# A change to a kernel

A Trainium2 kernel in raw Bass. Each change is traced through the code before it is run; then its result is given, and at the end why.

## The inputs

From the reference program:

~~~python
D_MODEL = 1024
BATCH = 1
SEQ = 256
DEPTH = 1
N_ATTN_HEADS = 8
HEAD_DIM = 64
D_ATTN = N_ATTN_HEADS * HEAD_DIM
ROT_DIM = HEAD_DIM // 4
ROPE_THETA = 500000.0
MOBA_BLOCK = 256
MOBA_TOPK = 3
MOBA_Q_CHUNK = 32
N_SSM_HEADS = 16
SSM_HEAD_DIM = 64
D_SSM = N_SSM_HEADS * SSM_HEAD_DIM
SSM_GROUPS = 2
SSM_HEADS_PER_GROUP = N_SSM_HEADS // SSM_GROUPS
D_STATE = 128
CONV_K = 4
SSD_CHUNK = 256
D_CONV = D_SSM + 2 * SSM_GROUPS * D_STATE
DT_MIN = 0.001
DT_MAX = 0.1
D_MIX = D_ATTN + D_SSM
D_IN_PROJ = 3 * D_ATTN + D_SSM + D_CONV + N_SSM_HEADS
SPLIT_POINTS = (D_ATTN, 2 * D_ATTN, 3 * D_ATTN, 3 * D_ATTN + D_SSM, 3 * D_ATTN + D_SSM + D_CONV)
D_FF = 2816
FFN_RESIDUAL_WEIGHT = 0.5
EPS = 1e-6
kernel_name = "hymba_moba_ssd_macaron_layer"
_drawn_inputs = setup_inputs
def setup_inputs(seed: int = 0) -> dict:
    key = jax.random.key(seed)
    ks = jax.random.split(key, 20)
    f32 = jnp.float32
    def normal(k, shape, scale):
        return jax.random.normal(k, shape, f32) * scale
    def gain(k, shape):
        return 1.0 + 0.02 * jax.random.normal(k, shape, f32)
    dt_init = jnp.exp(jax.random.uniform(ks[9], (DEPTH, N_SSM_HEADS), f32,
                                         math.log(DT_MIN), math.log(DT_MAX)))
    return {
        "x": normal(ks[0], (BATCH, SEQ, D_MODEL), 1.0),
        "ffn1_norm": gain(ks[1], (DEPTH, D_MODEL)),
        "ffn1_w1": normal(ks[2], (DEPTH, D_MODEL, D_FF), D_MODEL ** -0.5),
        "ffn1_w3": normal(ks[3], (DEPTH, D_MODEL, D_FF), D_MODEL ** -0.5),
        "ffn1_w2": normal(ks[4], (DEPTH, D_FF, D_MODEL), D_FF ** -0.5),
        "mix_norm": gain(ks[5], (DEPTH, D_MODEL)),
        "w_in": normal(ks[6], (DEPTH, D_MODEL, D_IN_PROJ), D_MODEL ** -0.5),
        "conv_w": normal(ks[7], (DEPTH, CONV_K, D_CONV), CONV_K ** -0.5),
        "conv_b": normal(ks[8], (DEPTH, D_CONV), 0.01),
        "dt_bias": dt_init + jnp.log(-jnp.expm1(-dt_init)),
        "A_log": jnp.log(jax.random.uniform(ks[10], (DEPTH, N_SSM_HEADS), f32, 1.0, 16.0)),
        "D_skip": 1.0 + 0.1 * jax.random.normal(ks[11], (DEPTH, N_SSM_HEADS), f32),
        "attn_out_norm": gain(ks[12], (DEPTH, D_ATTN)),
        "ssd_out_norm": gain(ks[13], (DEPTH, D_SSM)),
        "w_out": normal(ks[14], (DEPTH, D_MIX, D_MODEL), D_MIX ** -0.5),
        "ffn2_norm": gain(ks[15], (DEPTH, D_MODEL)),
        "ffn2_w1": normal(ks[16], (DEPTH, D_MODEL, D_FF), D_MODEL ** -0.5),
        "ffn2_w3": normal(ks[17], (DEPTH, D_MODEL, D_FF), D_MODEL ** -0.5),
        "ffn2_w2": normal(ks[18], (DEPTH, D_FF, D_MODEL), D_FF ** -0.5),
        "final_norm": gain(ks[19], (D_MODEL,)),
    }
def setup_inputs(seed=0):
    import zlib
    import numpy as np
    out = dict(_drawn_inputs(seed))
    spreads = {}
    factors = {'ffn1_norm': 4.797,
     'conv_b': 7.336,
     'attn_out_norm': 6.924,
     'ssd_out_norm': 4.88,
     'ffn2_norm': 8.0,
     'final_norm': 2.846}
    for name, (base, spread) in spreads.items():
        noise = np.random.default_rng([zlib.crc32(name.encode()), seed]).standard_normal(out[name].shape)
        drawn = base * np.exp(spread * noise) if base else spread * noise
        out[name] = jnp.asarray(drawn.astype(out[name].dtype))
    for name, factor in factors.items():
        out[name] = (out[name] * factor).astype(out[name].dtype)
    return out
~~~

## The kernel

This version passes the check below. Parts that the changes do not touch are left out, as marked.

~~~python
from contextlib import ExitStack
import numpy as np
import concourse.bass as bass
from concourse import mybir
P = 128
SEQ, D, F = 256, 1024, 2816
TT = SEQ // P
KD = D // P
HEADS, HD, ROT = 8, 64, 16
D_ATTN = HEADS * HD
SH, SP_, GROUPS = 16, 64, 2
D_SSM = SH * SP_
N_STATE, TAPS = 128, 4
D_CONV = D_SSM + 2 * GROUPS * N_STATE
D_IN = 3 * D_ATTN + D_SSM + D_CONV + SH
D_MIX = D_ATTN + D_SSM
# ... lines 17 to 44 left out
C_ID, C_TRI, C_COS, C_SIN, C_SEL, C_AHEAD, C_END = 0, 128, 384, 416, 448, 464, 720
LEAST = -3.0e38
DT_ROWS = 3 * SH
def mix_row(r):
    return {0: 4, 1: 8, 2: 0}[r // 4] + r % 4
def shape_constants():
# ... lines 51 to 60 left out
    for r in range(SH):
        c[[r, 2 * SH + r], C_SEL + r] = 1.0
    return c
def build(nc, x_in, w1s, w3s, w2s, norms, w_in, conv_w, conv_b, dt_bias, A_log, D_skip,
# ... lines 65 to 67 left out
    with ExitStack() as ctx:
        def sb(name, shape, dtype=f32):
            return ctx.enter_context(nc.sbuf_tensor(name, shape, dtype))
        def sem(name):
            return ctx.enter_context(nc.semaphore(name))
# ... lines 73 to 78 left out
        normed = sb("normed", [P, TT, D_MIX])
# ... lines 80 to 82 left out
        small = sb("small", [P, 2, SH])
        conv_rows = sb("conv_rows", [(TAPS + 1) * CT, P])
        conv_p = sb("conv_p", [P, TAPS + 1, CT])
        wdt = sb("wdt", [P, KD, SH])
        wdt_parts = sb("wdt_parts", [P, KD, DT_ROWS], f32r)
        sumsq = sb("sumsq", [P, 2, 10])
        mean_sq = sb("mean_sq", [P, 10])
# ... lines 90 to 95 stand in the diff
        gu_lo = sb("gu_lo", [P, 2, SEQ], f32r)
        bias_col = sb("bias_col", [DT_ROWS, 1])
        dtT = sb("dtT", [DT_ROWS, SEQ])
        conv_acc = sb("conv_acc", [P, 4, SEQ])
        silu_g = conv_acc[:, 0, :]
        x_tok = sb("x_tok", [P, TT, D_SSM])
        z_silu = sb("z_silu", [P, TT, D_SSM])
        dts = sb("dts", [P, 8, TT, SH])
        csT = sb("csT", [SH, SEQ])
        cs_heads = nc.dram_tensor("cs_heads", (SH, SEQ), f32, kind="Internal").ap()
        cb = sb("cb", [P, GROUPS, 384])
        decay = sb("decay", [P, 2, 384])
        mix_m = sb("mix_m", [P, 2, 384])
        cs_rows = mix_m[:, 0, 0:TT * P].rearrange("p (t c) -> p t c", t=TT)
        tok_rows = sb("tok_rows", [P, 3, TT, D_ATTN])
        q_tok, k_tok, v_tok = (tok_rows[:, j, :, :] for j in range(3))
        gu = q_tok[:, 0, :].rearrange("p (j l) -> p j l", j=2)
        rot_t = v_tok[:, 0, 0:SEQ].rearrange("p (t h r) -> p t h r", t=TT, h=HEADS)
# ... lines 114 to 119 stand in the diff
        asum_lo = sb("asum_lo", [P, 4, P], f32r)
        sb("mixer_rest", [P, 1024])
        w2_sum = x_tok[:, :, :].rearrange("p t d -> p (t d)").rearrange("p (b c) -> p b c", b=4)
        asum = q_tok[:, 1, :].rearrange("p (b c) -> p b c", b=4)
        raw_odd = tok_rows[:, 1:3, :, :].rearrange("p j t d -> p (j t d)")
        probs = decay
        probsT = xbc[:, :, :].rearrange("p c l -> p (c l)").rearrange("p (h l) -> p h l", h=HEADS)
        row_max = sb("row_max", [P, HEADS, TT])
        row_bias = sb("row_bias", [P, HEADS, TT])
        row_sum = sb("row_sum", [P, TT, HEADS])
# ... lines 130 to 135 stand in the diff
        cos_t = cst[:, C_COS:C_COS + TT * ROT].rearrange("p (t r) -> p t r", t=TT)
        sin_t = cst[:, C_SIN:C_SIN + TT * ROT].rearrange("p (t r) -> p t r", t=TT)
        ahead = cst[:, C_AHEAD:C_AHEAD + SEQ]
# ... lines 139 to 221 left out
        cs_tok_ready = sem("cs_tok_ready")
        csT_done = sem("csT_done")
        csT_ready = sem("csT_ready")
        cs_stored = sem("cs_stored")
        cs_loaded = [sem(f"cs_loaded{j}") for j in range(4)]
# ... lines 227 to 229 left out
        cb_done = sem("cb_done")
        cb_ready = sem("cb_ready")
# ... lines 232 to 243 stand in the diff
        qkT_done = sem("qkT_done")
        qkT_ready = sem("qkT_ready")
# ... lines 246 to 253 left out
        def cs_row(h):
            if h < 8:
                return norm_w[:, h // 4, (h % 4) * SEQ:(h % 4 + 1) * SEQ]
            t, c = h % 4 // 2, h % 2 * SEQ
            return normed[:, t, c:c + SEQ] if h < 12 else z_silu[:, t, 512 + c:512 + c + SEQ]
# ... lines 259 to 312 left out
        def _(sp):
            def load_x(t, c):
                cols = slice(c * 512, (c + 1) * 512)
                sp.dma_start(x[:, t, cols], x_in[t * P:(t + 1) * P, cols]).then_inc(x_loaded[2 * t + c], 16)
# ... lines 317 to 369 left out
            for t, c in ((0, 0), (0, 1), (1, 0)):
                sp.wait_ge(scaled_right if c else scaled_left, 6 + t + 1)
                cols = slice(c * 512, (c + 1) * 512)
                sp.dma_start(out[t * P:(t + 1) * P, cols], normed[:, t, cols]).then_inc(out_stored, 16)
            sp.wait_ge(out_stored, 16 * 2 * TT)
        @block.gpsimd
        def _(pool):
# ... lines 377 to 385 left out
            def left_mean(n, t):
                r = 2 * (n % 2) + t
                pool.wait_ge(sq_ready, sq_count(n, t) + 1)
                pool.tensor_scalar(mean_sq[:, r:r + 1], sumsq[:, 0, r:r + 1], EPS, None, ALU.add).then_inc(left_mean_ready, 1)
            def mean_power(n, t):
                r = 2 * (n % 2) + t
                pool.wait_ge(mean_ready, 2 * n + t + 1)
                pool.tensor_tensor(rstd[:, r:r + 1], row_mean[:, r:r + 1], minus_half[:, :], ALU.pow).then_inc(rstd_ready, 1)
# ... lines 394 to 396 left out
            def weigh_first():
# ... lines 398 to 400 left out
                pool.tensor_tensor(normed[:, 0, left], x[:, 0, left], norm_w[:, 1, left], ALU.mult).then_inc(out_weighed, 1)
            def scale_weighed():
# ... lines 403 to 405 left out
                pool.tensor_scalar(left, left, rstd[:, 2:3], None, ALU.mult).then_inc(scaled_left, 1)
            def mix_rstd(col, order):
# ... lines 408 to 410 left out
                pool.tensor_tensor(rstd[:, col:col + 1], m, minus_half[:, :], ALU.pow).then_inc(rstd_ready, 1)
            def rotate(tok):
                v = tok[:, :, :].rearrange("p t (h d) -> p t h d", h=HEADS)
                for t in range(TT):
                    r = v[:, t, :, 0:ROT]
                    sn = sin_t[:, t, :].unsqueeze(1).to_broadcast([P, HEADS, ROT])
                    cs = cos_t[:, t, :].unsqueeze(1).to_broadcast([P, HEADS, ROT])
# ... lines 418 to 421 left out
                    pool.tensor_tensor(r, r, rot_t[:, t, :, :], ALU.add).then_inc(rotated, 1)
            def softplus():
# ... lines 424 to 435 left out
                step(pool.tensor_scalar(w, dt, -1.0, None, ALU.mult))
                pool.tensor_tensor(w, w, dts[:, 3, 0, :].unsqueeze(1).to_broadcast([P, TT, SH]),
                                   ALU.mult).then_inc(a_ready, 1)
            def fold(n):
                for j, (t, c, part) in enumerate(((0, 0, T4), (0, 1, T1), (1, 1, T3), (1, 0, T3))):
# ... lines 441 to 446 left out
                    xs = x[:, t, c * 512:(c + 1) * 512]
                    pool.tensor_tensor(xs, w2_sum[:, part, :], xs, ALU.add).then_inc(folded, 1)
            def params_loads():
                pool.dma_start(wdt[:, :, :], w_in[:, D_IN - SH:D_IN].rearrange("(k p) f -> p k f", p=P)).then_inc(params_loaded, 16)
                pool.dma_start(conv_rows[0:TAPS * CT, :], conv_w.rearrange("k (c p) -> (k c) p", p=P)).then_inc(params_loaded, 16)
                pool.dma_start(conv_rows[TAPS * CT:, :], conv_b.rearrange("(c p) -> c p", p=P)).then_inc(params_loaded, 16)
                for j, v in enumerate((D_skip, A_log)):
                    pool.dma_start(small[:, j, :], v.partition_broadcast(P)).then_inc(params_loaded, 16)
                pool.dma_start(bias_col[0:SH, :], dt_bias.rearrange("(h a) -> h a", a=1)).then_inc(params_loaded, 16)
                pool.dma_start(norm_w[:, 1, :], norms[1].partition_broadcast(P)).then_inc(norm_loaded[1], 16)
                pool.dma_start(mix_w[:, 0:D_ATTN], attn_norm.partition_broadcast(P)).then_inc(mix_w_loaded, 16)
                pool.dma_start(mix_w[:, D_ATTN:], ssd_norm.partition_broadcast(P)).then_inc(mix_w_loaded, 16)
            def cb_mask():
                for g in range(GROUPS):
                    pool.wait_ge(cb_ready, g + 1)
                    own = cb[:, g, :].rearrange("p (j c) -> p j c", c=P)[:, 0:3:2, :]
                    pool.tensor_tensor(own, own, tri[:, 0:P].unsqueeze(1).to_broadcast([P, 2, P]), ALU.mult).then_inc(cb_masked, 1)
            def cs_spread():
                pool.wait_ge(csT_ready, 1)
                pool.dma_start(cs_heads, csT[:, :]).then_inc(cs_stored, 16)
# ... lines 467 to 470 left out
                for j, place in enumerate((norm_w[:, 0, :], norm_w[:, 1, :], normed[:, :, 0:512], z_silu[:, :, 512:1024])):
                    src = cs_heads[4 * j:4 * j + 4, :]
                    src = src.rearrange("a l -> (a l)") if j < 2 else src.rearrange("(t a) l -> t (a l)", t=TT)
                    pool.dma_start(place, src.partition_broadcast(P)).then_inc(cs_loaded[j], 16)
# ... lines 475 to 483 left out
            for t in range(TT):
                row_rstd(1, t)
# ... lines 486 to 493 stand in the diff
                        x_tok[:, t, j * 512:(j + 1) * 512].rearrange("p (h d) -> p h d", d=SP_),
                        skip16[:, 8 * j:8 * j + 8].unsqueeze(2).to_broadcast([P, 8, SP_]), ALU.mult).then_inc(skip_ready, 1)
            pool.wait_ge(consts_loaded, 16)
            pool.wait_ge(proj_out, 4)
            rotate(q_tok)
# ... lines 499 to 505 stand in the diff
            for t in range(TT):
                row_rstd(2, t)
# ... lines 508 to 514 left out
        def _(act):
# ... lines 516 to 527 left out
            def first_scale(t, c):
# ... lines 529 to 531 left out
                part = normed[:, t, c * 512:(c + 1) * 512]
                act.activation(part, part, ACT.Identity, scale=rstd[:, t:t + 1]).then_inc(done, 1)
# ... lines 534 to 543 left out
            def square_x(n, t, c):
                if n:
                    act.wait_ge(x_ready, 4 * (n - 1) + 2 * t + c + 1)
                cols, r = slice(c * 512, (c + 1) * 512), 2 * (n % 2) + t
                act.activation(z_silu[:, t, cols], x[:, t, cols], ACT.Square, scale=D ** -0.5,
                               accum_out=sumsq[:, c, r:r + 1]).then_inc(sq_ready, 1)
                if c == 1:
                    act.wait_ge(sq_ready, sq_count(n, t) + 2)
                    act.wait_ge(left_mean_ready, 2 * n + t + 1)
                    act.activation(row_mean[:, r:r + 1], sumsq[:, 1, r:r + 1], ACT.Identity,
                                   bias=mean_sq[:, r:r + 1]).then_inc(mean_ready, 1)
            def scale_right(n, t):
# ... lines 556 to 558 left out
                act.activation(right, right, ACT.Identity, scale=rstd[:, r:r + 1]).then_inc(scaled_right, 1)
# ... lines 560 to 605 left out
            def fold_copy(n):
                act.wait_ge(first_products, PAIRS * (n + 1))
                act.activation(w2_sum[:, T4, :], bank[:, P_BANK[1], :], ACT.Copy, scale=0.5).then_inc(fold_copied, 1)
# ... lines 609 to 612 left out
            def product_hi(n, i, odd, cols=SEQ):
# ... lines 614 to 616 left out
                act.activation(gu_hi[:, odd, 0:cols], gu[:, odd, 0:cols], ACT.Copy).then_inc(gu_hi_ready, 1)
# ... lines 618 to 724 left out
            act.activation(wdt_parts[:, :, 0:SH], wdt[:, :, :], ACT.Copy).then_inc(wdt_hi_ready, 1)
            act.activation(wdt_parts[:, :, SH:2 * SH], wdt[:, :, :], ACT.Copy).then_inc(wdt_hi_ready, 1)
# ... lines 727 to 746 left out
            def first_tap(j):
# ... lines 748 to 753 left out
                act.activation(conv_acc[:, j % 4, :], bank[:, conv_bank(j), 0:SEQ], ACT.Identity,
                               bias=conv_p[:, TAPS, c:c + 1], scale=conv_p[:, TAPS - 1, c:c + 1]).then_inc(tap_ready, 1)
            def conv_silu(j):
                act.wait_ge(taps_done, j + 1)
                act.activation(xbc[:, CONV_ORDER[j], :], conv_acc[:, j % 4, :], ACT.Silu).then_inc(xbc_ready, 1)
            def x_tok_out(j):
                for t in range(TT):
                    act.wait_ge(xT_done, TT * j + t + 1)
                    act.activation(x_tok[:, t, j * 512:(j + 1) * 512], bank[:, 6 + t, :], ACT.Copy).then_inc(x_tok_ready, 1)
            def decay_exp(h0):
                if h0 % 4 == 0:
# ... lines 765 to 777 stand in the diff
                    act.activation(conv_acc[:, 2 * t:2 * t + 2, :],
                                   normed[:, t, first_col:first_col + 512].rearrange("p (a b) -> p a b", a=2), ACT.Square,
# ... lines 780 to 785 left out
            def softmax_exp(h):
                act.wait_ge(max_ready, h + 1)
                for t, (a, b) in enumerate(((0, 128), (128, 384))):
                    act.activation(probs[:, h % 2, a:b], probs[:, h % 2, a:b], ACT.Exp,
                                   bias=row_bias[:, h, t:t + 1], scale=HD ** -0.5,
# ... lines 791 to 800 left out
            act.activation(dtT[:, :], bank[0:DT_ROWS, 7, 0:SEQ], ACT.Identity, bias=bias_col[:, :]).then_inc(dtT_ready, 1)
            for m in range(5, MIX_HALVES):
# ... lines 803 to 814 left out
                    softmax_exp(2 * (m - 29))
                    softmax_exp(2 * (m - 29) + 1)
# ... lines 817 to 822 stand in the diff
                    act.wait_ge(dt_arg, 1)
                    act.activation(dts[:, 2, :, :], dts[:, 1, :, :], ACT.Exp).then_inc(dt_exp, 1)
                    act.activation(dts[:, 3, 0, :], alog16, ACT.Exp).then_inc(neg_a_ready, 1)
                if 7 <= m < 19:
                    conv_silu(m - 7)
                if m == 13:
                    for g in range(GROUPS):
                        act.wait_ge(cb_done, g + 1)
                        act.activation(cb[:, g, :], bank[:, 4 + g, 0:384], ACT.Copy).then_inc(cb_ready, 1)
# ... lines 832 to 841 stand in the diff
                    for t in range(TT):
# ... lines 843 to 849 stand in the diff
                if m == 28:
                    for t in range(TT):
# ... lines 852 to 854 left out
                if m == 30:
                    square_mix(6, D_ATTN + 512, 2)
# ... lines 857 to 886 left out
            act.dma_start(out[P:2 * P, 512:1024], normed[:, 1, 512:1024]).then_inc(out_stored, 16)
        @block.vector
        def _(dve):
# ... lines 890 to 905 left out
            def update_x(n, t, c):
# ... lines 907 to 912 left out
                xs = x[:, t, c * 512:(c + 1) * 512]
                dve.scalar_tensor_tensor(xs, bank[:, 2 * t + c, :], 1.0 if n == 2 else 0.5, xs,
                                         ALU.mult, ALU.add).then_inc(x_ready, 1)
# ... lines 916 to 918 left out
            def first_weigh(t, c):
                dve.wait_ge(norm_spread, c + 1)
                cols = slice(c * 512, (c + 1) * 512)
                dve.tensor_tensor(normed[:, t, cols], x[:, t, cols], bank[:, 2 + c, :], ALU.mult).then_inc(first_weighed, 1)
# ... lines 923 to 927 left out
            def weigh_x(n, t, c):
# ... lines 929 to 931 left out
                cols = slice(c * 512, (c + 1) * 512)
                dve.tensor_tensor(normed[:, t, cols], x[:, t, cols], norm_w[:, n % 2, cols], ALU.mult).then_inc(weighed, 1)
            def scale_left(n, t):
# ... lines 935 to 937 left out
                dve.tensor_scalar(left, left, rstd[:, r:r + 1], None, ALU.mult).then_inc(scaled_left, 1)
            def norm_half(n, t, c):
# ... lines 940 to 942 left out
                r, cols = 2 * (n % 2) + t, slice(c * 512, (c + 1) * 512)
                return dve.scalar_tensor_tensor(normed[:, t, cols], x[:, t, cols], rstd[:, r:r + 1], norm_w[:, n % 2, cols],
                                                ALU.mult, ALU.mult)
            def hT_lo_part(count, bank_n, row, t):
                dve.wait_ge(hT_hi_ready, count)
                part = slice(t * P, (t + 1) * P)
                dve.tensor_tensor(hT_lo[:, row:row + 4, part],
                                  bank[:, bank_n, :].rearrange("p (k c) -> p k c", k=4),
                                  hT_hi[:, row:row + 4, part].bitcast(f32), ALU.subtract).then_inc(hT_ready, 1)
# ... lines 952 to 1020 left out
            def fold_left():
                xs = x[:, 1, 0:512]
                dve.wait_ge(fold_sum, 2)
                dve.tensor_tensor(xs, w2_sum[:, T3, :], xs, ALU.add).then_inc(folded, 1)
            def fold_right(n, t):
                dve.wait_ge(last_products, 3 * n + 2)
                dve.wait_ge(folded, 4 * n + t + 2)
                xs = x[:, t, 512:1024]
# ... lines 1029 to 1079 left out
            def pair_mul(n, t):
# ... lines 1081 to 1083 left out
                dve.tensor_tensor(gu_tok, u, s, ALU.mult).then_inc(pair_gu_ready, 1)
# ... lines 1085 to 1140 left out
            dve.scalar_tensor_tensor(normed[:, 0, right], x[:, 0, right], rstd[:, 0:1], bank[:, 3, :],
                                     ALU.mult, ALU.mult).then_inc(scaled_right, 1)
# ... lines 1143 to 1155 left out
            left = normed[:, 1, 0:512]
            dve.wait_ge(first_weighed, 2)
            dve.tensor_scalar(left, left, rstd[:, 1:2], None, ALU.mult).then_inc(scaled_left, 1)
# ... lines 1159 to 1177 left out
            dve.tensor_tensor(wdt_parts[:, :, 2 * SH:], wdt[:, :, :], wdt_parts[:, :, 0:SH].bitcast(f32),
# ... lines 1179 to 1181 left out
            v = dts[:, 0, :, :]
            def softplus_argument():
                dve.wait_ge(dt_done, 1)
                step(dve.tensor_copy(v, bank[:, 6, 0:TT * SH].rearrange("p (t h) -> p t h", t=TT)))
                dve.scalar_tensor_tensor(dts[:, 1, :, :], v, -1.0, v, ALU.mult, ALU.min).then_inc(dt_arg, 1)
            def atanh_argument():
                e, w, p = (dts[:, j, :, :] for j in (2, 4, 5))
                dve.wait_ge(dt_exp, 1)
                step(dve.tensor_scalar(w, e, 2.0, None, ALU.add))
                step(dve.reciprocal(p, w))
                dve.tensor_tensor(e, e, p, ALU.mult).then_inc(atanh_arg, 1)
            def cumsum_out():
# ... lines 1194 to 1200 stand in the diff
            def conv_taps(j0):
                dve.wait_ge(tap_ready, j0 + 2)
                done = {}
                for s in (1, 2, 3):
                    for j in (j0, j0 + 1):
                        acc, u, c = conv_acc[:, j % 4, :], bank[:, conv_bank(j), :], CONV_ORDER[j]
                        if s > 1:
                            dve.wait_ge(dve_step, done[j])
                        ins = dve.scalar_tensor_tensor(acc[:, s:SEQ], u[:, 0:SEQ - s],
                                                       conv_p[:, TAPS - 1 - s, c:c + 1], acc[:, s:SEQ],
                                                       ALU.mult, ALU.add)
                        if s < 3:
                            steps[0] += 1
                            ins.then_inc(dve_step, 1)
# ... lines 1215 to 1240 stand in the diff
            def mix_scale(col, cols, count):
                dve.wait_ge(mix_w_loaded, 32)
                for t in range(TT):
                    dve.wait_ge(rstd_ready, count + t + 1)
                    dve.scalar_tensor_tensor(normed[:, t, cols], normed[:, t, cols], rstd[:, col + t:col + t + 1],
                                             mix_w[:, cols], ALU.mult, ALU.mult).then_inc(scaled, 1)
            def score_max(h):
# ... lines 1248 to 1251 left out
                dve.tensor_tensor_reduce(kept[:, 0:128], s[:, 0:128], ahead[:, P:SEQ], 1.0, LEAST,
                                         ALU.add, ALU.max, row_max[:, h, 0:1])
                step(dve.tensor_tensor_reduce(kept[:, 128:384], s[:, 128:384], ahead[:, :], 1.0, LEAST,
                                              ALU.add, ALU.max, row_max[:, h, 1:2]))
                dve.tensor_scalar(row_bias[:, h, :], row_max[:, h, :], -(HD ** -0.5), None, ALU.mult).then_inc(max_ready, 1)
            def attention_out():
# ... lines 1258 to 1260 left out
                for t in range(TT):
                    dve.tensor_tensor(normed[:, t, 0:D_ATTN].rearrange("p (h d) -> p h d", d=HD),
                                      bank[:, 6 + t, :].rearrange("p (h d) -> p h d", d=HD),
                                      row_inv[:, t, :].unsqueeze(2).to_broadcast([P, HEADS, HD]), ALU.mult).then_inc(gated, 1)
            for m in (6, 7, 8):
                mix_lo(m)
# ... lines 1267 to 1280 stand in the diff
                if m == 32:
                    score_max(6)
# ... lines 1283 to 1287 left out
                if m == 7:
                    atanh_argument()
# ... lines 1290 to 1301 stand in the diff
                if m == 32:
                    mix_scale(6, slice(D_ATTN + 512, D_MIX), 6)
# ... lines 1304 to 1307 left out
                if m == 37:
                    mix_scale(8, slice(0, D_ATTN), 8)
# ... lines 1310 to 1340 left out
        def _(pe):
            def three(dst, lhs, rhs, start, stop):
                pe.matmul(dst, lhs[0], rhs[0], start=start, stop=False, skip_group_check=True)
                pe.matmul(dst, lhs[0], rhs[1], start=False, stop=False, skip_group_check=True)
                return pe.matmul(dst, lhs[1], rhs[0], start=False, stop=stop, skip_group_check=True)
            def hT(k, part):
                return hT_hi[:, k, part], hT_lo[:, k, part]
            def w_cols(slot, k):
                return tuple(w[:, slot, k * P:(k + 1) * P] for w in (w_hi, w_lo))
            def tok(t):
                return slice(t * P, (t + 1) * P)
            def columns_product(slot, dst, part=slice(0, SEQ), tiles=range(KD)):
                for k in tiles:
                    last = three(dst[:, part], w_cols(slot, k), hT(k, part), k == 0, k == KD - 1)
# ... lines 1355 to 1373 left out
            def down_second(n, i):
# ... lines 1375 to 1378 left out
                for j in (6, 5, 7):
                    last = product(n, j, start, stop)
                    if stop:
                        last.then_inc(last_products, 1)
                product(n, 3, start, False).then_inc(second_products, 1)
            def down_last(n):
                pe.wait_ge(last_ready, 2 * n + 2)
                pe.wait_ge(gu_split, FT * (n + 1))
                for t in range(TT):
                    for c in range(2):
                        for j in range(2):
                            slot = FFN_SLOT[n][j]
                            last = three(bank[:, 2 * t + c, :], (gu_hi[:, j, tok(t)], gu_lo[:, j, tok(t)]),
                                         tuple(w[:, slot, c * 512:(c + 1) * 512] for w in (w_hi, w_lo)),
                                         t + c + 1 - j == 3, j == 1)
                        last.then_inc(acc_ready, 1)
# ... lines 1395 to 1410 left out
            def pair_product(n, t, odd):
                s, other = FFN_SLOT[n][2 * odd:2 * odd + 2]
                dst = bank[:, t, odd * 2 * P:(odd + 1) * 2 * P].rearrange("p (w c) -> p w c", w=2)
                for k in range(KD):
# ... lines 1415 to 1420 left out
                    last = three(dst, hT(k, tok(t)), tuple(w[:, s:other + 1:other - s, k * P:(k + 1) * P] for w in (w_hi, w_lo)),
                                 k == 0, k == KD - 1)
                return last
            def pair_transposes(n, t):
                pe.wait_ge(pair_gu_ready, 2 * n + t + 1)
                for j in range(2):
                    a = j * SEQ + t * P
                    last = pe.transpose(bank[:, PAIR_T_BANK, a:a + P], normed[:, t, j * P:(j + 1) * P], ident)
# ... lines 1429 to 1432 left out
            def ffn(n):
                h0 = FFN_HALF0[n]
# ... lines 1435 to 1454 left out
            def transpose_rows(t, col, bank_n):
                for k in range(4):
                    last = pe.transpose(bank[:, bank_n, k * P:(k + 1) * P],
                                        normed[:, t, col + k * P:col + (k + 1) * P], ident)
                last.then_inc(transposed, 1)
# ... lines 1460 to 1481 left out
            def dt_product():
                pe.wait_ge(wdt_ready, 1)
                for k in range(KD):
                    h_hi, h_lo = hT(k, slice(0, SEQ))
                    pe.matmul(bank[0:DT_ROWS, 7, 0:SEQ], wdt_parts[:, k, :], h_hi, start=k == 0, stop=False,
                              skip_group_check=True)
                    last = pe.matmul(bank[0:SH, 7, 0:SEQ], wdt_parts[:, k, 0:SH], h_lo, start=False,
                                     stop=k == KD - 1, skip_group_check=True)
                last.then_inc(dtT_done, 1)
            def dt_transposes():
                pe.wait_ge(dtT_ready, 1)
                pe.wait_ge(consts_loaded, 16)
                for t in range(TT):
                    last = pe.matmul(bank[:, 6, t * SH:(t + 1) * SH], dtT[:, tok(t)], cst[0:DT_ROWS, C_SEL:C_SEL + SH],
                                     start=True, stop=True)
                last.then_inc(dt_done, 1)
# ... lines 1498 to 1504 left out
            def cumsum():
# ... lines 1506 to 1509 left out
                pe.matmul(bank[:, 6, SH:2 * SH], tri[:, 0:P], a[:, 1, :], start=False, stop=True).then_inc(cs_done, 1)
            def cumsum_T():
                pe.wait_ge(cs_tok_ready, 2)
                for t in range(TT):
                    last = pe.transpose(bank[:, 7, tok(t)], cs_rows[:, t, :], ident)
                last.then_inc(csT_done, 1)
            def cb_products():
                pe.wait_ge(xbc_ready, 4)
                for g in range(GROUPS):
                    b, c = xbc[:, 8 + g, :], xbc[:, 10 + g, :]
                    pe.matmul(bank[:, 4 + g, 0:SEQ], b[:, 0:P], c, start=True, stop=True)
                    pe.matmul(bank[:, 4 + g, SEQ:SEQ + P], b[:, P:SEQ], c[:, P:SEQ], start=True, stop=True).then_inc(cb_done, 1)
            def x_transposes(j):
                pe.wait_ge(xbc_ready, 4 + 4 * (j + 1))
                if j == 1:
                    pe.wait_ge(x_tok_ready, 2)
                else:
                    pe.wait_ge(csT_ready, 1)
                for t in range(TT):
                    for k in range(4):
                        last = pe.transpose(bank[:, 6 + t, k * P:(k + 1) * P], xbc[:, 4 * j + k, tok(t)], ident)
                    last.then_inc(xT_done, 1)
            def chunk_part(m, t):
                b, q, slot = chunk_bank(chunk_of(m)), m % 4, mix_half(m)[1]
                for k in range(2):
                    last = three(bank[:, b + t, :], hT(2 * q + k, tok(t)),
                                 tuple(w[:, slot, k * 512:(k + 1) * 512] for w in (w_hi, w_lo)),
                                 q == 0 and k == 0, q == 3 and k == 1)
                return last
            def first_chunk():
# ... lines 1540 to 1544 left out
                for t in range(TT):
                    for m in range(4):
# ... lines 1547 to 1551 left out
                        last = chunk_part(m, t)
                        if t == 1:
                            last.then_inc(half_used, 1)
                        elif m == 3:
                            last.then_inc(z0_first, 1)
            def chunk_half(m):
# ... lines 1558 to 1562 left out
                if m == M_CHUNK["z1"]:
                    pe.wait_ge(qkT_ready, 2)
                if m == M_CHUNK["v"]:
# ... lines 1566 to 1581 stand in the diff
                    pe.wait_ge(scaled, count + t + 1)
                    transpose_rows(t, col, 4 + t)
            def qk_transposes(tensor, bank0, count):
                pe.wait_ge(rotated, count)
                for t in range(TT):
                    for k in range(4):
                        last = pe.transpose(bank[:, bank0 + t, k * P:(k + 1) * P], tensor[:, t, k * P:(k + 1) * P], ident)
                    last.then_inc(qkT_done, 1)
            def scores(h0):
                if h0 == 0:
                    pe.wait_ge(qkT_ready, 4)
                    pe.wait_ge(hT_ready, 10)
                elif h0 == 2:
                    pe.wait_ge(proj_out, 8)
                else:
                    pe.wait_ge(probsT_ready, h0 - 2)
                p, heads = h0 // 2, [(h, slice(HD * (h % 2), HD * (h % 2 + 1))) for h in (h0, h0 + 1)]
                for h, r in heads:
                    pe.matmul(bank[:, score_bank(h), 0:P], qT[r, p, 0:P], kT[r, p, 0:P], start=True, stop=True)
                for h, r in heads:
                    pe.matmul(bank[:, score_bank(h), P:P + SEQ], qT[r, p, P:SEQ], kT[r, p, :],
                              start=True, stop=True).then_inc(scores_done, 1)
            def probs_transposes(h):
# ... lines 1605 to 1607 left out
                for a in range(3):
                    last = pe.transpose(bank[:, probs_bank(h), a * P:(a + 1) * P],
                                        probs[:, h % 2, a * P:(a + 1) * P], ident)
                last.then_inc(probsT_done, 1)
            def pv(h):
# ... lines 1613 to 1619 stand in the diff
                pe.matmul(bank[:, 7, c], pt[:, SEQ:SEQ + P], v_tok[:, 1, c], start=False, stop=True).then_inc(pv_done, 1)
            def out_part(j, t, c):
                slot = mix_half(M_OUT + j)[1]
                return three(bank[:, 2 * t + c, :], hT(mix_row(OUT_ROWS[j]), tok(t)),
                             tuple(w[:, slot, c * 512:(c + 1) * 512] for w in (w_hi, w_lo)), j == 0, j == 11)
            def out_half(j):
# ... lines 1626 to 1631 left out
                for t in range(TT):
# ... lines 1633 to 1635 left out
                    for c in range(2):
                        last = out_part(j, t, c)
                last.then_inc(half_used, 1)
            def out_attention():
                pe.wait_ge(hT_ready, 14)
                for c in range(2):
                    for j in range(8, 12):
                        if c == 0:
                            pe.wait_ge(half_ready, MIX_HALF0 + M_OUT + j + 1)
                        last = out_part(j, 0, c)
                    last.then_inc(acc_ready, 1)
# ... lines 1647 to 1655 left out
            for m in range(M_CONV, M_OUT + 8):
# ... lines 1657 to 1667 left out
                if m == 13:
                    cumsum_T()
                if m == 16:
# ... lines 1671 to 1679 stand in the diff
                    qk_transposes(k_tok, 0, 4)
                if m == 27:
                    mix_transposes(0, D_ATTN, cb_ready, 2)
# ... lines 1683 to 1695 left out
                if m == 34:
                    pv(6)
                    pv(7)
                    mix_transposes(2, D_ATTN + 512, probsT_ready, HEADS)
# ... lines 1700 to 1753 left out
~~~

## The check

Each version is built for the chip and then run in the instruction-level simulator with its race detector on. The run must end, and the outputs must be finite and agree with the reference within bounds. A version can fail by a data race, a semaphore race, a deadlock, NaN or inf, wrong values, a read of memory that it has not written, or a refusal by the build. The simulator fills memory that was never written with NaN and refuses most reads of bytes that still belong to an earlier tile.

## Change 1, to the kernel above

~~~diff
--- before.py
+++ after.py
@@ -90,6 +90,7 @@
         rstd = sb("rstd", [P, 10])
         row_mean = sb("row_mean", [P, 4])
         minus_half = sb("minus_half", [P, 1])
+        no_use = sb("no_use", [P, 1])
         norm_row = norm_w[0:1, 0, :]
         ones_row = mix_w[0:1, D:D + P]
         gu_hi = sb("gu_hi", [P, 2, SEQ], f32r)
@@ -114,6 +115,8 @@
         with ExitStack() as mixer:
             xbc, qT, kT = (mixer.enter_context(nc.sbuf_tensor(name, shape, f32)) for name, shape in (
                 ("xbc", [P, CT, SEQ]), ("qT", [P, HEADS // 2, SEQ]), ("kT", [P, HEADS // 2, SEQ])))
+        xdt = [xbc[:, first:first + 4, :].rearrange("p (t a) l -> p t (a l)", t=TT) for first in (8, 0)]
+        yT = xbc[:, 4:6, :]
         sums_hi = sb("sums_hi", [P, 3, 512], f32r)
         sums_lo = sb("sums_lo", [P, 3, 512], f32r)
         asum_hi = sb("asum_hi", [P, 4, P], f32r)
@@ -130,6 +133,7 @@
         row_inv = sb("row_inv", [P, TT, HEADS])
         bank = ctx.enter_context(nc.psum_tensor("bank", [P, 8, 512], f32))
         G_BANK, U_BANK = 4, 5
+        YT_BANK, Y_BANK = 6, 7
         PAIR_T_BANK = 6
         T_BANKS = (6, 7)
         ident, tri = cst[:, C_ID:C_ID + P], cst[:, C_TRI:C_TRI + SEQ]
@@ -232,12 +236,14 @@
         cb_masked = sem("cb_masked")
         xT_done = sem("xT_done")
         x_tok_ready = sem("x_tok_ready")
+        xdt_ready = sem("xdt_ready")
         skip_ready = sem("skip_ready")
         proj_out = sem("proj_out")
-        decay_arg = sem("decay_arg")
         decay_ready = sem("decay_ready")
         m_ready = sem("m_ready")
         y_done = sem("y_done")
+        yT_ready = sem("yT_ready")
+        y_back = sem("y_back")
         y_added = sem("y_added")
         gated = sem("gated")
         rotated = sem("rotated")
@@ -486,8 +492,8 @@
             softplus()
             cb_mask()
             cs_spread()
-            for t in range(TT):
-                for j in range(2):
+            for j in range(2):
+                for t in range(TT):
                     pool.wait_ge(x_tok_ready, 2 * j + t + 1)
                     pool.tensor_tensor(
                         normed[:, t, D_ATTN + j * 512:D_ATTN + (j + 1) * 512].rearrange("p (h d) -> p h d", d=SP_),
@@ -499,7 +505,7 @@
             pool.wait_ge(proj_out, 6)
             rotate(k_tok)
             for j in range(2):
-                pool.wait_ge(decay_ready, 4 * (j + 1))
+                pool.wait_ge(decay_ready, 8 * (j + 1))
                 pool.dma_start(norm_w[:, j, :], norms[2 + j].partition_broadcast(P)).then_inc(norm_loaded[2 + j], 16)
             for col in range(4, 10):
                 mix_rstd(col, col + 5)
@@ -765,13 +771,10 @@
                     act.wait_ge(cs_loaded[h0 // 4], 16)
                 for h in (h0, h0 + 1):
                     if h >= 2:
-                        act.wait_ge(m_ready, 2 * (h - 1))
+                        act.wait_ge(m_ready, h - 1)
                     for s, (a, b) in enumerate(((0, 256), (256, 384))):
-                        act.activation(decay[:, h % 2, a:b], cs_row(h)[:, s * P:], ACT.Relu,
-                                       bias=dts[:, 7, s, h:h + 1], scale=-1.0).then_inc(decay_arg, 1)
-                for h in (h0, h0 + 1):
-                    act.wait_ge(decay_arg, 2 * (h + 1))
-                    act.activation(decay[:, h % 2, :], decay[:, h % 2, :], ACT.Exp, scale=-1.0).then_inc(decay_ready, 1)
+                        act.activation(decay[:, h % 2, a:b], cs_row(h)[:, s * P:], ACT.Exp,
+                                       bias=dts[:, 7, s, h:h + 1]).then_inc(decay_ready, 1)
             def square_mix(col, first_col, count):
                 for t in range(TT):
                     act.wait_ge(gated, count + t + 1)
@@ -817,6 +820,8 @@
                 if m == 32:
                     softmax_exp(6)
                     softmax_exp(7)
+                if 21 <= m < 28:
+                    decay_exp(2 * (m - 20))
                 for split in splits(m):
                     mix_hi(split)
                 if m == 6:
@@ -832,10 +837,10 @@
                 if m == 17:
                     x_tok_out(0)
                 if m == 19:
+                    act.activation(no_use[:, :], minus_half[:, :], ACT.Exp)
                     x_tok_out(1)
-                if 20 <= m < 28:
-                    decay_exp(2 * (m - 20))
                 if m == 20:
+                    decay_exp(0)
                     for t in range(TT):
                         chunk_out("q", t, ACT.Copy, q_tok)
                 if m == 24:
@@ -843,7 +848,7 @@
                         chunk_out("k", t, ACT.Copy, k_tok)
                 if m == 23:
                     qkT_out(qT, 2, 0)
-                if m == 25:
+                if m == 26:
                     square_mix(4, D_ATTN, 0)
                 if m == 27:
                     qkT_out(kT, 0, TT)
@@ -1194,7 +1199,7 @@
                 dve.wait_ge(cs_done, 1)
                 cs = bank[:, 6, 0:TT * SH].rearrange("p (t h) -> p t h", t=TT)
                 dve.tensor_copy(cs_rows[:, :, 0:SH], cs).then_inc(cs_tok_ready, 1)
-                dve.tensor_copy(dts[:, 7, :, :], cs).then_inc(cs_tok_ready, 1)
+                dve.tensor_scalar(dts[:, 7, :, :], cs, -1.0, None, ALU.mult).then_inc(cs_tok_ready, 1)
             def cumsum_T_out():
                 dve.wait_ge(csT_done, 1)
                 dve.tensor_copy(csT[:, :], bank[0:SH, 7, 0:SEQ]).then_inc(csT_ready, 1)
@@ -1215,26 +1220,36 @@
                             done[j] = steps[0]
                         else:
                             ins.then_inc(taps_done, 1)
+            def xdt_out(j):
+                for t in range(TT):
+                    dve.wait_ge(x_tok_ready, TT * j + t + 1)
+                    dve.tensor_tensor(xdt[j][:, t, :].rearrange("p (h d) -> p h d", d=SP_),
+                                      x_tok[:, t, 512 * j:512 * (j + 1)].rearrange("p (h d) -> p h d", d=SP_),
+                                      dts[:, 6, t, 8 * j:8 * j + 8].unsqueeze(2).to_broadcast([P, 8, SP_]),
+                                      ALU.mult).then_inc(xdt_ready, 1)
             def weigh(h):
-                g = h // 8
                 if h == 0:
                     dve.wait_ge(cb_masked, 2)
                 if h >= 2:
-                    dve.wait_ge(y_done, h - 1)
-                dve.wait_ge(decay_ready, h + 1)
-                for s, (a, b) in enumerate(((0, 256), (256, 384))):
-                    dve.scalar_tensor_tensor(mix_m[:, h % 2, a:b], cb[:, g, a:b], dts[:, 6, s, h:h + 1],
-                                             decay[:, h % 2, a:b], ALU.mult, ALU.mult).then_inc(m_ready, 1)
-            def ssd_add(g):
-                cols = slice(D_ATTN + 512 * g, D_ATTN + 512 * (g + 1))
-                dve.wait_ge(y_done, 8 * (g + 1))
-                dve.wait_ge(skip_ready, 4)
-                for t in range(TT):
-                    dve.tensor_tensor(normed[:, t, cols], bank[:, 6 + t, :], normed[:, t, cols], ALU.add).then_inc(y_added, 1)
+                    dve.wait_ge(y_done, h // 2)
+                dve.wait_ge(decay_ready, 2 * (h + 1))
+                dve.scalar_tensor_tensor(mix_m[:, h % 2, :], decay[:, h % 2, :], 1.0, cb[:, h // 8, :],
+                                         ALU.min, ALU.mult).then_inc(m_ready, 1)
+            def yT_copy(p):
+                dve.wait_ge(y_done, p + 1)
+                if p >= 2:
+                    dve.wait_ge(y_back, p - 1)
+                dve.tensor_copy(yT[:, p % 2, :], bank[:, YT_BANK, p % 2 * SEQ:(p % 2 + 1) * SEQ]).then_inc(yT_ready, 1)
+            def y_add(p):
+                dve.wait_ge(y_back, p + 1)
+                dve.wait_ge(skip_ready, 2 * (p // 4 + 1))
+                part = normed[:, :, D_ATTN + P * p:D_ATTN + P * (p + 1)]
+                y = bank[:, Y_BANK, p % 2 * SEQ:(p % 2 + 1) * SEQ].rearrange("p (t c) -> p t c", t=TT)
+                dve.tensor_tensor(part, y, part, ALU.add).then_inc(y_added, 1)
             def ssd_gate(g):
                 cols = slice(D_ATTN + 512 * g, D_ATTN + 512 * (g + 1))
                 for t in range(TT):
-                    dve.wait_ge(y_added, 2 * g + t + 1)
+                    dve.wait_ge(y_added, 4 * (g + 1))
                     dve.wait_ge(proj_out, 8 if g else 2)
                     dve.tensor_tensor(normed[:, t, cols], normed[:, t, cols], z_silu[:, t, 512 * g:512 * (g + 1)],
                                       ALU.mult).then_inc(gated, 1)
@@ -1267,14 +1282,16 @@
             dve.wait_ge(consts_loaded, 16)
             softplus_argument()
             for m in range(5, MIX_HALVES):
-                if m in (24, 28):
-                    ssd_add(m // 4 - 6)
+                if 20 <= m < 28:
+                    weigh(2 * (m - 20))
+                    weigh(2 * (m - 20) + 1)
+                if 21 <= m < 29:
+                    yT_copy(m - 21)
+                if 22 <= m < 30:
+                    y_add(m - 22)
                 if m == 28:
                     for t in range(TT):
                         hT_lo_part(8 + t + 1, 4 + t, 8, t)
-                if m == 24:
-                    weigh(8)
-                    weigh(9)
                 if 29 <= m < 32:
                     score_max(2 * (m - 29))
                     score_max(2 * (m - 29) + 1)
@@ -1290,12 +1307,13 @@
                 if m == 13:
                     cumsum_out()
                     cumsum_T_out()
-                if 20 <= m < 28 and m != 24:
-                    weigh(2 * (m - 20))
-                    weigh(2 * (m - 20) + 1)
-                if m == 24:
+                if m == 18:
+                    xdt_out(0)
+                if m == 19:
+                    xdt_out(1)
+                if m == 25:
                     ssd_gate(0)
-                if m == 26:
+                if m == 27:
                     mix_scale(4, slice(D_ATTN, D_ATTN + 512), 4)
                 if m == 29:
                     ssd_gate(1)
@@ -1566,16 +1584,31 @@
                     pe.wait_ge(qkT_ready, 4)
                 chunk_part(m, 0)
                 chunk_part(m, 1).then_inc(half_used, 1)
-            def ssd_out(h):
-                pe.wait_ge(m_ready, 2 * (h + 1))
-                if h == 0:
+            def ssd_out(p):
+                pe.wait_ge(m_ready, 2 * (p + 1))
+                if p == 0:
                     pe.wait_ge(x_tok_ready, 4)
-                if h == 8:
-                    pe.wait_ge(y_added, 2)
-                m, c, o = mix_m[:, h % 2, :], slice(h * SP_, (h + 1) * SP_), slice((h % 8) * SP_, (h % 8 + 1) * SP_)
-                pe.matmul(bank[:, 6, o], m[:, 0:P], x_tok[:, 0, c], start=True, stop=True)
-                pe.matmul(bank[:, 7, o], m[:, P:SEQ], x_tok[:, 0, c], start=True, stop=False)
-                pe.matmul(bank[:, 7, o], m[:, SEQ:SEQ + P], x_tok[:, 1, c], start=False, stop=True).then_inc(y_done, 1)
+                    pe.wait_ge(xdt_ready, 4)
+                if p >= 1:
+                    pe.wait_ge(yT_ready, p)
+                heads = [(mix_m[:, h, :], slice((2 * p + h) % 8 * SP_, ((2 * p + h) % 8 + 1) * SP_), slice(h * SP_, (h + 1) * SP_))
+                         for h in range(2)]
+                xs, a = xdt[p // 4], p % 2 * SEQ
+                for m, c, r in heads:
+                    pe.matmul(bank[r, YT_BANK, a:a + SEQ], xs[:, 0, c], m[:, 0:SEQ], start=True, stop=False,
+                              skip_group_check=True)
+                for m, c, r in heads:
+                    last = pe.matmul(bank[r, YT_BANK, a + P:a + SEQ], xs[:, 1, c], m[:, SEQ:SEQ + P], start=False, stop=True,
+                                     skip_group_check=True)
+                last.then_inc(y_done, 1)
+            def y_transposes(p):
+                pe.wait_ge(yT_ready, p + 1)
+                if p >= 1:
+                    pe.wait_ge(y_added, p)
+                for t in range(TT):
+                    a = p % 2 * SEQ + t * P
+                    last = pe.transpose(bank[:, Y_BANK, a:a + P], yT[:, p % 2, tok(t)], ident)
+                last.then_inc(y_back, 1)
             def mix_transposes(count, col, free, free_count):
                 pe.wait_ge(free, free_count)
                 for t in range(TT):
@@ -1613,7 +1646,7 @@
                 pe.wait_ge(probsT_ready, h + 1)
                 if h == 0:
                     pe.wait_ge(proj_out, 10)
-                    pe.wait_ge(y_added, 4)
+                    pe.wait_ge(y_added, 8)
                 pt, c = probsT[:, h, :], slice(h * HD, (h + 1) * HD)
                 pe.matmul(bank[:, 6, c], pt[:, 0:P], v_tok[:, 0, c], start=True, stop=True)
                 pe.matmul(bank[:, 7, c], pt[:, P:SEQ], v_tok[:, 0, c], start=True, stop=False)
@@ -1671,9 +1704,10 @@
                     x_transposes(0)
                 if m == 18:
                     x_transposes(1)
+                if 21 <= m < 29:
+                    y_transposes(m - 21)
                 if 20 <= m < 28:
-                    ssd_out(2 * (m - 20))
-                    ssd_out(2 * (m - 20) + 1)
+                    ssd_out(m - 20)
                 if m == 22:
                     qk_transposes(q_tok, 2, 2)
                 if m == 26:
~~~

### Trace

1. Hunks in order.
 - `no_use` [P,1] is new. `xdt` and `yT` are views of `xbc` (slices 8..11, 0..3 and 4..5). `YT_BANK, Y_BANK = 6, 7`.
 - Semaphores `xdt_ready`, `yT_ready`, `y_back` are added and `decay_arg` removed.
 - The Pool skip loop becomes j-outer, and its `decay_ready` wait becomes 8*(j+1).
 - `decay_exp` becomes one Exp per part with a negated bias. It moves ahead of `mix_hi` for m 21..27; `square_mix(4)` moves to m 26.
 - A dummy Exp writes `no_use` at m 19.
 - `dts[:, 7]` becomes the negated cumsum.
 - DVE gains `xdt_out`, `yT_copy`, `y_add` and a one-instruction `weigh`; gate and scale move to 25 and 27.
 - PE `ssd_out` takes a head pair and makes Yᵀ, `y_transposes` is new, and `pv` waits for `y_added` 8.

2. Views. `xbc[:, 8:12, :]` as `p (t a) l -> p t (a l)` gives [P,2,512], as does slice 0:4. Is live data overwritten? Slices 8..11 are B and C, read by `cb_products`. `xdt_out(0)` waits for `x_tok_ready`, which follows `xT_done` from `x_transposes(0)`. That is later on PE, where the Trainium skill (TensorE) says matmuls complete in program order. `xdt[1]` covers 0..3, read by `x_transposes(0)`, finished before `x_tok_ready` 3. `yT` covers 4..5, read by `x_transposes(1)`, finished before `x_tok_ready` 4, which `ssd_out(0)` awaits before `y_done` 1. All three overlays close.

3. The first operand of `xdt_out` beyond `x_tok` is `dts[:, 6]`, the dt from Pool. `x_transposes(0)` waits for `csT_ready`, which descends from the cumsum and so from `a_ready`, after softplus. The order exists transitively. `xdt_ready` reaches 4 and `ssd_out(0)` waits for 4.

4. Decay counts. Each head increments `decay_ready` twice. `weigh(h)` waits for 2*(h+1): 2, 4, ..., 32. Pool waits for 8 (heads 0..3, `norm_w` row 0) and 16 (heads 4..7, row 1), as the old 4 and 8 meant. `m_ready` is now one per head, and `decay_exp(h)` waits for h-1, so `weigh(h-2)` has read the buffer. For h=2 that is 1; for h=15, 14. These agree.

5. `mix_m` reuse: `weigh(h)` waits for `y_done` h//2. h=2 needs pair 0, h=9 needs 4, h=15 needs 7. Each is the pair that last read that slot.

6. Values. The score block is exp(cs_l − cs_s), with the bias −cs_s from the negated `dts[:, 7]`. `cs_row(h)[:, s * P:]` has 256 columns for s=0 and 128 for s=1, matching a..b. On causal entries the argument is at most zero and `min` with 1.0 does nothing. On l < s the argument is positive; `min` gives 1 and the masked `cb` zero removes it. The middle block, columns 128..255, is wholly causal. dt has moved from the weight to `xdt`, so the product is unchanged.

7. Can the Exp overflow? The old Relu held the exponent argument at or below zero; that guard is gone. dt_bias gives dt up to about 0.1, raised by a projection of unit spread, and A reaches 16. Over 127 steps a fast head can pass 88, for example 0.1·16·127 = 203. So +inf may lie in `decay`, as the skill (ScalarE) gives overflow for exp far positive. `ALU.min` with 1.0 comes before the product, so inf·0 never forms and results stay finite. The risk left is whether a transient inf in SBUF is itself refused; the printed lines do not settle that.

8. `ssd_out` shapes: lhsT is `xs[:, 0, c]` [128,64], rhs is `m[:, 0:SEQ]` [128,256], and the output is 64 partitions at 0 or 64. Start partitions 0 and 64 are legal column tiles per the skill. Each `start=True` clears bits over the bank in its own quadrants: 0-1 for head 0, 2-3 for head 1. The second head's start therefore spares the first. The accumulating matmul covers a+128..a+255, with bits set. The earlier pair's half of the bank only loses bits, not data.

9. Banks. PE writes bank 6 for pair p after `yT_ready` p, so `yT_copy(p-1)` has finished reading. PE writes bank 7 for p after `y_added` p, so `y_add(p-1)` has finished. `x_tok_out(1)` reads banks 6 and 7 on ACT and is covered by `x_tok_ready` 4. `pv` waits for `y_added` 8, after the last `yT_copy` and `y_add`. No bank is shared in time.

10. `yT` slots: `yT_copy(p)` waits for `y_back` p-1, so `y_transposes(p-2)` is done; for p=7 that is 6. `y_transposes` puts token tile t at p%2*256+t*128, and `y_add` reads `p (t c)`, the same layout. Its target is columns D_ATTN+128p, two heads. `skip_ready` 2 or 4 matches the Pool loop's new j-outer order, whose wait 2j+t+1 runs 1, 2, 3, 4.

11. Deadlock, first trip. ACT m20 does `decay_exp(0)`; DVE m20 `weigh(0)`, `weigh(1)`; PE m20 `ssd_out(0)`; DVE m21 `weigh(2)`, `weigh(3)`, needing `y_done` 1, then `yT_copy(0)`; PE m21 `y_transposes(0)`, `ssd_out(1)`; DVE m22 `y_add(0)`. Middle: PE m24 needs `yT_copy(3)` and `y_add(2)`, both at DVE m24, which needs `y_back` 3 from PE m23. Last: PE m28 `y_transposes(7)` needs `yT_copy(7)` and `y_add(6)` at DVE m28, and `y_add(7)` follows at 29. No cycle appears. The slot waits inside `mix_hi` and `mix_lo` are left out.

12. Gate chain: `ssd_gate(0)` at DVE 25 follows `y_add(3)`, `y_added` 4; `square_mix(4)` at ACT 26; `mix_scale` at DVE 27; `mix_transposes(0)` at PE 27 after `ssd_out(7)`. DVE 27 needs PE only through `ssd_out(6)` and `y_transposes(5)` from m26. The chain moves forward.

13. `probsT` reuses all of `xbc`. Its transposes follow `ssd_out(7)` and `y_transposes(7)` on PE, and its copy's source is `probsT_done`. `no_use` is 4 bytes a row and never read; `minus_half` was consumed by Pool's pow before `rstd_ready`, on which ACT's earlier scales depend.

14. Counts, banks, overlays and algebra all close. The riskiest new access is the unclamped Exp into `decay`, made harmless by `ALU.min, ALU.mult` in `weigh`. A refusal of transient inf is the main doubt; the forecast is a pass with that reservation.

Verdict before the run: it passes the check (chance of passing: 60 in 100).

### Result

The version produced NaN or inf.

~~~text
NonfiniteError: dt.float32@norm_w_set+1024:[[2048, 128], [1, 256]]_acted has 2488 nonfinite elements, 7.5927734375%
~~~

## Trying a fix

Step 7 found the overflow and left its refusal open. Offset 1024 in `norm_w` with 256 columns is head 1, part s=0: the activation result itself holds 2488 infinities, before `ALU.min` acts. The argument needs clamping before Exp, which requires positive `dts[:, 7]` as Relu bias.

~~~diff
--- before.py
+++ after.py
@@ -240,4 +240,5 @@
         skip_ready = sem("skip_ready")
         proj_out = sem("proj_out")
+        decay_arg = sem("decay_arg")
         decay_ready = sem("decay_ready")
         m_ready = sem("m_ready")
@@ -774,6 +775,11 @@
                         act.wait_ge(m_ready, h - 1)
                     for s, (a, b) in enumerate(((0, 256), (256, 384))):
-                        act.activation(decay[:, h % 2, a:b], cs_row(h)[:, s * P:], ACT.Exp,
-                                       bias=dts[:, 7, s, h:h + 1]).then_inc(decay_ready, 1)
+                        act.activation(decay[:, h % 2, a:b], cs_row(h)[:, s * P:], ACT.Relu,
+                                       bias=dts[:, 7, s, h:h + 1], scale=-1.0).then_inc(decay_arg, 1)
+                for h in (h0, h0 + 1):
+                    for s, (a, b) in enumerate(((0, 256), (256, 384))):
+                        act.wait_ge(decay_arg, 2 * h + s + 1)
+                        act.activation(decay[:, h % 2, a:b], decay[:, h % 2, a:b], ACT.Exp,
+                                       scale=-1.0).then_inc(decay_ready, 1)
             def square_mix(col, first_col, count):
                 for t in range(TT):
@@ -1200,5 +1206,5 @@
                 cs = bank[:, 6, 0:TT * SH].rearrange("p (t h) -> p t h", t=TT)
                 dve.tensor_copy(cs_rows[:, :, 0:SH], cs).then_inc(cs_tok_ready, 1)
-                dve.tensor_scalar(dts[:, 7, :, :], cs, -1.0, None, ALU.mult).then_inc(cs_tok_ready, 1)
+                dve.tensor_copy(dts[:, 7, :, :], cs).then_inc(cs_tok_ready, 1)
             def cumsum_T_out():
                 dve.wait_ge(csT_done, 1)
~~~

Relu(cs_s − cs_l) is never negative, so Exp with scale −1.0 stays between 0 and 1, and causal values are unchanged. Two Exps per head keep every `decay_ready` count, and each waits for its own Relu. One semaphore returns. The remaining risk is a race or a bank fault in the new pair products, hidden until now because the run stopped at head 1. Chance of passing: 84 in 100.

The patched version passed the check.

The run confirms that clamping before Exp removes the refused values and cures the fault; the patched version was not run on a chip. "head 1" is wrong in both texts: steps of 2048 count elements, so offset 1024 is head 4. "positive `dts[:, 7]`" is wrong: it holds cs, at most zero. The patch gives up Exp straight from `cs_row` and leaves `ALU.min` idle; adding the bias and taking `ALU.min` with 0.0 on DVE, before the Exp, could keep the negated bias (not run).

## Why change 1 failed

The check lists NaN or inf as a failure without limiting it to the outputs, and the message shows that an activation's result is covered. Before the change, `ACT.Relu` followed by Exp with `scale=-1.0` kept every Exp argument at or below zero, masked entries included. A chip would likely give correct values (not run), since `ALU.min` precedes the multiply; what failed here is the simulator's test of the result.

The trace in hindsight. Step 7 found the fault but ranked it too low. It derived "So +inf may lie in `decay`", from the right lines and a fair estimate (0.1·16·127 = 203), then closed with "The risk left is whether a transient inf in SBUF is itself refused; the printed lines do not settle that."

The printed lines do not say it outright, but they point one way: the check lists NaN or inf as a failure separate from wrong values and does not confine it to the outputs. Step 14 repeated the error by calling the Exp "made harmless by `ALU.min, ALU.mult`", which protects the final value and not the intermediate.

With `A_log` drawn up to log 16 and 128-step blocks, an exponent above 88.7 in some head was to be expected, so the overflow deserved to rank above a pass. Step 5 mixes pair numbers with counts: h=9 waits for count 4, whose last pair is 3, and h=15 for count 7, whose last pair is 6; its conclusion stands. The counts of step 4 and the algebra of step 6 hold on recounting, and the patched version keeps both `decay_ready` increments per head.

To carry over. When a clamp before an Exp is moved to after it, bound the Exp's argument over every element, masked ones included; under a check that rejects inf on the way, a later `min` does not help.
